# Reordering the first conv half's last taps against the second half's first taps, and moving the second half's LayerNorm, pool and pointwise stages earlier in the value-projection jobs

A Trainium2 kernel in raw Bass, reviewed for correctness before it was run.

## The reference

~~~python
import jax, jax.numpy as jnp
from jax import lax
import numpy as np
D_MODEL = 1024
BATCH = 1
SEQ = 1024
DEPTH = 1
CHUNK = 64
Q_BLOCK = 2 * CHUNK
D_MIX = D_MODEL
D_CONV = D_MIX // 4
D_POOL = D_MIX // 4
D_ATTN = D_MIX // 2
N_HEADS = 8
HEAD_DIM = D_ATTN // N_HEADS
CONV_K = 31
POOL_WINDOWS = (2, 4, 8, 16)
N_POOL_GROUPS = len(POOL_WINDOWS)
POOL_GROUP = D_POOL // N_POOL_GROUPS
D_FF = ((8 * D_MODEL // 3 + 127) // 128) * 128
FFN_CONV_K = 3
D_IN = 2 * D_CONV + D_POOL + 3 * D_ATTN
EPS = 1e-6
kernel_name = "hybrid_conv_pool_stickbreak_block"
def rmsnorm(x, g):
    xf = x.astype(jnp.float32)
    y = xf * lax.rsqrt(jnp.mean(xf * xf, axis=-1, keepdims=True) + EPS)
    return (y * g.astype(jnp.float32)).astype(x.dtype)
def layernorm(x, g, b):
    xf = x.astype(jnp.float32)
    mu = jnp.mean(xf, axis=-1, keepdims=True)
    var = jnp.mean(jnp.square(xf - mu), axis=-1, keepdims=True)
    y = (xf - mu) * lax.rsqrt(var + EPS)
    return (y * g.astype(jnp.float32) + b.astype(jnp.float32)).astype(x.dtype)
def causal_dwconv(x, w, b):
    k, c = w.shape
    y = lax.conv_general_dilated(
        x, w[:, None, :].astype(x.dtype), window_strides=(1,), padding=[(k - 1, 0)],
        dimension_numbers=("NWC", "WIO", "NWC"), feature_group_count=c)
    return y + b.astype(x.dtype)
def conformer_conv(a, gate, dw_w, dw_b, ln_g, ln_b, pw_w, pw_b):
    u = a * jax.nn.sigmoid(gate)
    u = causal_dwconv(u, dw_w, dw_b)
    u = jax.nn.silu(layernorm(u, ln_g, ln_b))
    return u @ pw_w + pw_b
def multiscale_pool(u, w, scale):
    b, s, _ = u.shape
    uf = u.astype(jnp.float32)
    cs = jnp.cumsum(uf, axis=1)
    count = jnp.arange(1, s + 1, dtype=jnp.float32)[None, :, None]
    groups = []
    for g, win in enumerate(POOL_WINDOWS):
        sl = slice(g * POOL_GROUP, (g + 1) * POOL_GROUP)
        c = cs[..., sl]
        lag = jnp.pad(c, ((0, 0), (win, 0), (0, 0)))[:, :s]
        groups.append((c - lag) / jnp.minimum(count, float(win)) - uf[..., sl])
    p = jnp.stack(groups, axis=2).astype(u.dtype)
    y = jnp.einsum("bsgc,gcd->bsgd", p, w).reshape(b, s, D_POOL)
    return y * scale
def stick_breaking_attention(q, k, v):
    s_len = q.shape[2]
    scale = HEAD_DIM ** -0.5
    outs = []
    for i0 in range(0, s_len, Q_BLOCK):
        kv = i0 + Q_BLOCK
        z = jnp.einsum("bhqd,bhkd->bhqk", q[:, :, i0:kv], k[:, :, :kv]).astype(jnp.float32) * scale
        t_pos = i0 + jnp.arange(Q_BLOCK)[:, None]
        s_pos = jnp.arange(kv)[None, :]
        mask = s_pos < t_pos
        log_keep = jnp.where(mask, jax.nn.log_sigmoid(-z), 0.0)
        log_stick = lax.cumsum(log_keep, axis=3, reverse=True) - log_keep
        a = jnp.where(mask, jnp.exp(jax.nn.log_sigmoid(z) + log_stick), 0.0)
        outs.append(jnp.einsum("bhqk,bhkd->bhqd", a.astype(v.dtype), v[:, :, :kv]))
    return jnp.concatenate(outs, axis=2)
def setup_inputs(seed: int = 0) -> dict:
    key = jax.random.key(seed)
    ks = jax.random.split(key, 20)
    f32 = jnp.float32
    nrm = lambda k, shape, s: jax.random.normal(k, shape, f32) * s
    return {
        "x": jax.random.normal(ks[0], (BATCH, SEQ, D_MODEL), f32),
        "norm1_g": 1.0 + nrm(ks[1], (DEPTH, D_MODEL), 0.05),
        "w_in": nrm(ks[2], (DEPTH, D_MODEL, D_IN), D_MODEL ** -0.5),
        "conv_dw_w": nrm(ks[3], (DEPTH, CONV_K, D_CONV), CONV_K ** -0.5),
        "conv_dw_b": nrm(ks[4], (DEPTH, D_CONV), 0.02),
        "conv_ln_g": 1.0 + nrm(ks[5], (DEPTH, D_CONV), 0.05),
        "conv_ln_b": nrm(ks[6], (DEPTH, D_CONV), 0.02),
        "conv_pw_w": nrm(ks[7], (DEPTH, D_CONV, D_CONV), D_CONV ** -0.5),
        "conv_pw_b": nrm(ks[8], (DEPTH, D_CONV), 0.02),
        "pool_w": nrm(ks[9], (DEPTH, N_POOL_GROUPS, POOL_GROUP, POOL_GROUP), POOL_GROUP ** -0.5),
        "pool_scale": 1.0 + nrm(ks[10], (DEPTH, D_POOL), 0.1),
        "w_out": nrm(ks[11], (DEPTH, D_MIX, D_MODEL), D_MIX ** -0.5),
        "norm2_g": 1.0 + nrm(ks[12], (DEPTH, D_MODEL), 0.05),
        "ffn_up": nrm(ks[13], (DEPTH, D_MODEL, 2 * D_FF), D_MODEL ** -0.5),
        "ffn_dw_w": nrm(ks[14], (DEPTH, FFN_CONV_K, D_FF), FFN_CONV_K ** -0.5),
        "ffn_dw_b": nrm(ks[15], (DEPTH, D_FF), 0.02),
        "ffn_down": nrm(ks[16], (DEPTH, D_FF, D_MODEL), D_FF ** -0.5),
        "final_g": 1.0 + nrm(ks[17], (D_MODEL,), 0.05),
    }
def reference(x, norm1_g, w_in, conv_dw_w, conv_dw_b, conv_ln_g, conv_ln_b, conv_pw_w,
              conv_pw_b, pool_w, pool_scale, w_out, norm2_g, ffn_up, ffn_dw_w, ffn_dw_b,
              ffn_down, final_g):
    b, s, _ = x.shape
    split_at = np.cumsum([D_CONV, D_CONV, D_POOL, D_ATTN, D_ATTN]).tolist()
    for l in range(DEPTH):
        h = rmsnorm(x, norm1_g[l])
        proj = h @ w_in[l]
        c_a, c_g, p_in, q, k, v = jnp.split(proj, split_at, axis=-1)
        y_conv = conformer_conv(c_a, c_g, conv_dw_w[l], conv_dw_b[l], conv_ln_g[l],
                                conv_ln_b[l], conv_pw_w[l], conv_pw_b[l])
        y_pool = multiscale_pool(p_in, pool_w[l], pool_scale[l])
        heads = lambda t: t.reshape(b, s, N_HEADS, HEAD_DIM).transpose(0, 2, 1, 3)
        y_attn = stick_breaking_attention(heads(q), heads(k), heads(v))
        y_attn = y_attn.transpose(0, 2, 1, 3).reshape(b, s, D_ATTN)
        mix = jnp.concatenate([y_conv, y_pool, y_attn], axis=-1)
        x = x + mix @ w_out[l]
        h2 = rmsnorm(x, norm2_g[l])
        val, gate = jnp.split(h2 @ ffn_up[l], 2, axis=-1)
        gate = jax.nn.gelu(causal_dwconv(gate, ffn_dw_w[l], ffn_dw_b[l]), approximate=False)
        x = x + (val * gate) @ ffn_down[l]
    return rmsnorm(x, final_g)
_drawn_inputs = setup_inputs
def setup_inputs(seed=0):
    import zlib
    import numpy as np
    out = dict(_drawn_inputs(seed))
    spreads = {}
    factors = {'conv_dw_b': 5.548,
     'conv_ln_g': 3.306,
     'conv_ln_b': 8.0,
     'conv_pw_b': 6.597,
     'ffn_dw_b': 5.833}
    for name, (base, spread) in spreads.items():
        noise = np.random.default_rng([zlib.crc32(name.encode()), seed]).standard_normal(out[name].shape)
        drawn = base * np.exp(spread * noise) if base else spread * noise
        out[name] = __import__('jax').numpy.asarray(drawn.astype(out[name].dtype))
    for name, factor in factors.items():
        out[name] = (out[name] * factor).astype(out[name].dtype)
    return out
~~~

## The kernel before

This version passed the check below.

Parts that the change does not touch are left out, as marked.

~~~python
from contextlib import ExitStack
import concourse.bass as bass
from concourse import mybir
F32 = mybir.dt.float32
F32R = mybir.dt.float32r
ALU = mybir.AluOpType
ACT = mybir.ActivationFunctionType
P = 128
S = 1024
D = 1024
KT = D // P
TT = S // P
CH = 512
UC = 256
UW = KT * UC
HEADS = 8
PAIRS = HEADS // 2
DH = 64
CONV_K = 31
POOL_WINDOWS = (2, 4, 8, 16)
PAD = max(POOL_WINDOWS)
D_CONV = 256
D_FF = 2816
FT = D_FF // P
NG = FT // 2
EPS = 1e-6
MASK = -float(2 ** 17)
SCALE = DH ** -0.5
VEC = {}
_at = 0
for _name, _n in (("g1", KT), ("g2", KT), ("conv_w", 2 * CONV_K), ("conv_b", 2), ("ln_g", 2), ("ln_b", 2),
                  ("pw_b", 2), ("pool_scale", 2), ("inv_win", 2), ("count_fix", 2 * PAD),
                  ("ffn_w", 3 * FT), ("ffn_b", FT)):
    VEC[_name] = _at
    _at += _n
NVEC = _at
U_GATE, U_A, U_POOL, U_QK0, U_V0, U_V1 = 0, 1, 2, 3, 4, 5
U_QK = U_V1
U_OUT = U_QK + PAIRS
U_FFN_GATE0, U_FFN_VAL0 = U_OUT + 4, U_OUT + 5
U_FFN = U_FFN_VAL0 + 1
NUNITS = U_FFN + 3 * (NG - 1) + 1
J_MIX = U_OUT + 2
NMIXJ = 4
# ... lines 45 to 47 left out
J_FFN = J_FFN_VAL0 + 1
J_DOWN_LAST = J_FFN + 3 * (NG - 1)
PJ_POOL = 8
PJ_QK0 = PJ_POOL + 4
CONV_JOBS = ((0, 0), (1, 0), (0, 1), (1, 1))
PJ_V = PJ_QK0 + 4
PJ_LOOP = PJ_V + 2 * TT
PJ_OUT = PJ_LOOP + 4 * (PAIRS - 1)
# ... lines 56 to 63 left out
TAKE = [3 * S] + [S * (st % 3) for st in range(2 * TT - 1)]
# ... lines 65 to 70 left out
def build(nc, x, vec, units, conv_pw, pool_bd, final_g, out):
    qk_dram = nc.dram_tensor("qk_scratch", [PAIRS, 2, P, 2, S], F32).ap()
    v_dram = nc.dram_tensor("v_scratch", [TT, P, HEADS, 2 * DH], F32).ap()
    mix_dram = nc.dram_tensor("mix_scratch", [KT, P, S], F32).ap()
    x_tiles = x.rearrange("b (t p) d -> p (b t) d", p=P)
    out_tiles = out.rearrange("b (t p) d -> (b t) p d", p=P)
    with ExitStack() as ctx:
        def sem(name):
            return ctx.enter_context(nc.semaphore(name))
        def sb(where, name, shape, dt=F32):
            return where.enter_context(nc.sbuf_tensor(name, shape, dt))
        psum = ctx.enter_context(nc.psum_tensor("psum", [P, 8, CH], F32))
# ... lines 83 to 96 left out
        with ExitStack() as mixers:
# ... lines 98 to 104 left out
            with ExitStack() as first:
# ... lines 106 to 115 left out
                pw_lo = sb(first, "pw_lo", [P, 2, D_CONV], F32R)
                conv_u = sb(first, "conv_u", [P, 2, CONV_K - 1 + S])
                ln_root = sb(first, "ln_root", [P, S])
                ln_rstd = sb(first, "ln_rstd", [P, S])
                conv_acc = sb(first, "conv_acc", [P, 2, S])
                mm_hi = sb(first, "mm_hi", [P, 2, S], F32R)
                mm_lo = sb(first, "mm_lo", [P, 2, S], F32R)
                sig_gate = sb(first, "sig_gate", [P, 2, S])
            with ExitStack() as attention:
                qs = [sb(attention, f"qs{a}", [P, S], F32R) for a in range(2)]
# ... lines 126 to 143 left out
        names = """consts_loaded small_loaded const_set masks_ready squared var_ready root_ready act_step dve_step
            pool_step rows_scaled tr_ready norm_hi norm_lo stage_loaded split_hi split_lo job_ready
            small_hi small_lo padded pool_mean pool_hi pool_lo pool_mm pool_out
            ln_hi ln_lo ln_sum ln_centred ln_sq_hi ln_sq_lo ln_var ln_rooted ln_scaled ln_affine
            swish_done swish_hi swish_lo pw_mm pw_out pool_written mix_written v_hi nat_hi nat_lo
            scores_ready scores_read stick_done tr_at_ready at_hi_done at_lo_done av_done low_copied
# ... lines 150 to 267 left out
        def _(pool):
# ... lines 269 to 284 left out
            pool.wait_ge(s["squared"], TT)
            nc.gpsimd.memset(conv_u[:, :, 0:CONV_K - 1], 0.0).then_inc(s["padded"], 1)
            nc.gpsimd.memset(ones_r[:].bitcast(F32), 1.0).then_inc(s["padded"], 1)
            pool.wait_ge(s["norm_lo"], 2 * KT)
# ... lines 289 to 333 left out
            for i in range(2):
                pool.dma_start(mix_dram[i], sig_gate[:, i, :]).then_inc(s["mix_written"], 16)
            pool.wait_ge(s["mix_written"], 32)
            for b in range(2):
# ... lines 338 to 347 left out
        def _(pe):
# ... lines 349 to 353 left out
                    if n % 16 >= 4:
                        pe.wait_ge(s["norm_lo"], n - 3)
                    for q in range(4):
                        last = nc.tensor.transpose(bank[4 + k % 4][:, q * P:(q + 1) * P],
                                                   src[:, (4 * h if r == 0 else 0) + q, k * P:(k + 1) * P], ident[:])
                    last.then_inc(s["tr_ready"], 1)
            def products(out, w, a, k, first, last):
                for n, (lhs, rhs) in enumerate(((w[0], a[0]), (w[0], a[1]), (w[1], a[0]))):
                    ins = nc.tensor.matmul(out, lhs, rhs, start=(first and n == 0), stop=(last and n == 2))
                return ins
            def weight_pair(slot, k, i):
                return [w[slot][:, k, i * P:(i + 1) * P] for w in (w_hi, w_lo)]
            def act_pair(k, c):
                return [t[:, k, c * CH:(c + 1) * CH] for t in (act_hi, act_lo)]
            def project(out, slot, q):
                for k in range(KT):
                    ins = products(out, weight_pair(slot, k, q % 2), act_pair(k, q // 2), k, k == 0, k == KT - 1)
                return ins
            def token_rows(out, slot, t):
                for k in range(KT):
                    a = [x_[:, k, t * P:(t + 1) * P] for x_ in (act_hi, act_lo)]
                    w = [w_[slot][:, k, :] for w_ in (w_hi, w_lo)]
                    ins = products(out, a, w, k, k == 0, k == KT - 1)
                return ins
            def channel_sums(b, c, name):
                for n in range(4):
                    src = (mm_hi, mm_lo)[n % 2]
                    ins = nc.tensor.matmul(bank[b], ones_r[:], src[:, n // 2, c * CH:(c + 1) * CH],
                                           start=(n == 0), stop=(n == 3))
                ins.then_inc(s[name], 1)
            def pointwise(c):
                pe.wait_ge(s["swish_lo"], 2 * c + 2)
                if c == 1:
                    pe.wait_ge(s["pool_out"], 2)
                for m in range(2):
                    for k in range(2):
                        ins = products(bank[6 + m], [w[:, k, m * P:(m + 1) * P] for w in (pw_hi, pw_lo)],
                                       [t[:, k, c * CH:(c + 1) * CH] for t in (mm_hi, mm_lo)], k, k == 0, k == 1)
                    ins.then_inc(s["pw_mm"], 1)
            pe.wait_ge(s["masks_ready"], 3)
            norm_transposes(0, 0)
            units_first = {0: U_GATE, 1: U_A, PJ_POOL: U_POOL, PJ_QK0: U_QK0, PJ_V: U_V0, PJ_V + TT: U_V1}
            for j in range(PJ_LOOP):
                if j in units_first:
                    pe.wait_ge(s["split_lo"], units_first[j] + 1)
                if j == 0:
                    pe.wait_ge(s["norm_lo"], KT)
                if j == 4:
                    pe.wait_ge(s["norm_lo"], 2 * KT)
                if PJ_V <= j < PJ_V + 4:
                    pe.wait_ge(s["nat_lo"], j - PJ_V + 1)
                elif j >= 4:
                    pe.wait_ge(job_read[j % 4], j // 4 - (j > PJ_V))
                if j < PJ_POOL:
                    kind, i = CONV_JOBS[j % 4]
                    ins = project(bank[j % 4], kind, i + 2 * (j // 4))
                elif j < PJ_V:
                    ins = project(bank[j % 4], (j - PJ_POOL) // 4, j % 4)
                else:
                    ins = token_rows(bank[j % 4][:, 0:UC], (j - PJ_V) // TT, (j - PJ_V) % TT)
                ins.then_inc(s["job_ready"], 1)
                if j in (1, 2):
                    norm_transposes(0, 1, range(4 * (j - 1), 4 * j))
                for c, after in enumerate((PJ_QK0 + 1, PJ_V + 8)):
                    if j == after:
                        pe.wait_ge(s["padded"], 2)
                        pe.wait_ge(s["ln_lo"], 2 * c + 2)
                        if c == 1:
                            pe.wait_ge(s["pool_out"], 3)
                        channel_sums(4, c, "ln_sum")
                for c, after in enumerate((PJ_QK0 + 3, PJ_V + 10)):
                    if j == after:
                        pe.wait_ge(s["ln_sq_lo"], 2 * c + 2)
                        if c == 1:
                            pe.wait_ge(s["pool_out"], 4)
                        channel_sums(5, c, "ln_var")
                if j == PJ_V + 4:
                    pointwise(0)
                if j == PJ_V + 6:
                    pe.wait_ge(s["pool_lo"], 4)
                    pe.wait_ge(s["small_lo"], 2)
                    pe.wait_ge(s["pw_out"], 2)
                    for n in range(4):
                        i = n % 2
                        ins = products(bank[(6, 7, 4, 5)[n]], (pb_hi[:, i, :], pb_lo[:, i, :]), pool_parts(n), 0,
                                       True, True)
                        ins.then_inc(s["pool_mm"], 1)
                if j == PJ_V + 14:
                    pointwise(1)
            def scores(p, st):
                a, i = st // 8, st % 8
                if i % 4 == 0:
                    pe.wait_ge(qk_loaded[a][i // 4], p * 64 + 64)
                for u, (c0, n) in enumerate(score_units(i)):
                    idx = unit_index(a, i, u)
                    pe.wait_ge(s["scores_read"], p * 24 + (idx + 1))
                    out = bank[idx % 3]
                    for hl in range(2):
                        if hl == 1 and c0 + n == max(P * (i + 1), 256):
                            m0 = P if i == 0 else 0
                            nc.tensor.matmul(out[:, n - 256:n], ident_r[:], mask[:, m0:m0 + 256],
                                             start=False, stop=False)
                        ins = nc.tensor.matmul(out[:, 0:n], qs[a][:, i * P:(i + 1) * P], ks[a][:, hl, c0:c0 + n],
                                               start=(hl == 0), stop=(hl == 1))
                    ins.then_inc(s["scores_ready"], 1)
            def weight_transposes(p, st):
                a, i = st // 8, st % 8
                pe.wait_ge(s["stick_done"], p * 16 + (st + 1))
                for u, slots in enumerate(slot_groups(i)):
                    idx = unit_index(a, i, u)
                    pe.wait_ge(s["at_lo_done"], p * 24 + (idx + 1))
                    for n, slot in enumerate(slots):
                        b = 2 * (i // 2) + 1 - slot
                        ins = nc.tensor.transpose(bank[3 + idx % 2][:, n * P:(n + 1) * P],
                                                  take[:, TAKE[st] + b * P:TAKE[st] + (b + 1) * P], ident[:])
                    ins.then_inc(s["tr_at_ready"], 1)
            def values(p, c):
                a, j = c // 4, c % 4
                if j == 0:
                    pe.wait_ge(v_loaded[a], p * 16 + 16)
                pe.wait_ge(s["at_lo_done"], p * 24 + (unit_index(a, 2 * j + 1, len(slot_groups(2 * j + 1)) - 1) + 3))
                pe.wait_ge(s["mix_added"], p * 8 + (c + 1))
                for slot in range(2 * j + 2):
                    for t in (at_hi, at_lo):
                        ins = nc.tensor.matmul(bank[5][:, 0:2 * P], vs[a][:, 2 * j + 1 - slot, :], t[:, j % 2, slot, :],
                                               start=(slot == 0 and t is at_hi),
                                               stop=(slot == 2 * j + 1 and t is at_lo))
                ins.then_inc(s["av_done"], 1)
            def next_rows(p, v):
                at = 8 * (v - 2)
                q = at // 24
                if at == 0:
                    pe.wait_ge(s["split_lo"], p + (U_QK + 2))
                if at % 24 == 0:
                    pe.wait_ge(s["nat_lo"], p * 4 + (4 + q - 1))
                for m in range(at % 24, at % 24 + 8):
                    k, n = m // 3, m % 3
                    w, t = weight_pair(0, k, q % 2), act_pair(k, q // 2)
                    ins = nc.tensor.matmul(bank[6 + q % 2], w[n // 2], t[n % 2], start=(m == 0), stop=(m == 23))
                if m == 23:
                    ins.then_inc(s["job_ready"], 1)
            def out_bank(m):
                return bank[6 + m] if m < 2 else bank[(m - 2) % 4]
            def out_products(m, ks):
                for k in ks:
                    t, slot = m % TT, (m // TT) % 2
                    ins = products(out_bank(m)[:, 0:UC], [x_[:, k, t * P:(t + 1) * P] for x_ in (act_hi, act_lo)],
                                   [w_[slot][:, k, :] for w_ in (w_hi, w_lo)], k, k == 0, k == KT - 1)
                return ins
            def early_output(v):
                if v == 10:
# ... lines 505 to 585 left out
        def _(act):
# ... lines 587 to 632 left out
            def gates(c, tiles=range(2)):
                for i in tiles:
                    nc.scalar.activation(sig_gate[:, i, c * CH:(c + 1) * CH], job(4 * c + 2 * i),
                                         ACT.Sigmoid).then_inc(job_read[2 * i], 1)
            gates(0, [0])
# ... lines 638 to 652 left out
            def rows_high(pair, q):
                first = isinstance(pair, int)
                act.wait_ge(s["job_ready"], PJ_QK0 + q + 1 if first else pair * 4 + (PJ_LOOP - 4 + q + 1))
                if not first or q > 1:
                    act.wait_ge(nat_written[q % 2], pair * 32 + 16 * (q // 2))
                src = bank[q] if first else bank[6 + q % 2]
                nc.scalar.activation(nat[:, q % 2, 0, :], src, ACT.Copy).then_inc(s["nat_hi"], 1)
            def tiles(c):
                return [(2 * c + i, i, slice(c * CH, (c + 1) * CH)) for i in range(2)]
            def ln_high(c):
                for n, i, t in tiles(c):
                    act.wait_ge(conv_tap[i], CONV_K * (c + 1))
                    nc.scalar.activation(mm_hi[:, i, t], conv_acc[:, i, t], ACT.Copy).then_inc(s["ln_hi"], 1)
            def ln_squares(c):
                for n, i, t in tiles(c):
                    act.wait_ge(s["ln_centred"], n + 1)
                    own.done(nc.scalar.activation(sig_gate[:, i, t], conv_acc[:, i, t], ACT.Square))
                    nc.scalar.activation(mm_hi[:, i, t], sig_gate[:, i, t], ACT.Copy).then_inc(s["ln_sq_hi"], 1)
            def ln_roots(c):
                act.wait_ge(s["ln_var"], c + 1)
                nc.scalar.activation(ln_root[:, c * CH:(c + 1) * CH], bank[5], ACT.Sqrt, scale=1.0 / D_CONV,
                                     bias=eps[:]).then_inc(s["ln_rooted"], 1)
            def swish_parts(c):
                for n, i, t in tiles(c):
                    act.wait_ge(s["ln_scaled"], n + 1)
                    nc.scalar.activation(conv_u[:, i, t], conv_acc[:, i, t], ACT.Sigmoid, scale=vcol("ln_g", i),
                                         bias=vcol("ln_b", i)).then_inc(s["ln_affine"], 1)
                    nc.scalar.activation(sig_gate[:, i, t], conv_acc[:, i, t], ACT.Identity, scale=vcol("ln_g", i),
                                         bias=vcol("ln_b", i)).then_inc(s["ln_affine"], 1)
            def swish_high(c):
                for n, i, t in tiles(c):
                    act.wait_ge(s["swish_done"], n + 1)
                    nc.scalar.activation(mm_hi[:, i, t], conv_acc[:, i, t], ACT.Copy).then_inc(s["swish_hi"], 1)
            def conv_out(c):
                for n, m, t in tiles(c):
                    act.wait_ge(s["pw_mm"], n + 1)
                    nc.scalar.activation(sig_gate[:, m, t], bank[6 + m], ACT.Identity,
                                         bias=vcol("pw_b", m)).then_inc(s["pw_out"], 1)
            ln_high(0)
            rows_high(0, 0)
            rows_high(0, 1)
            ln_squares(0)
            rows_high(0, 2)
            rows_high(0, 3)
            act.wait_ge(s["masks_ready"], 3)
            ln_roots(0)
            split_high(U_V1, flat(w_hi[1]))
            swish_parts(0)
            swish_high(0)
            def write_values(n):
                j = PJ_V + n
                act.wait_ge(job_read[j % 4], j // 4)
                half, t = n // TT, n % TT
                act.dma_start(v_dram[t, :, 4 * half:4 * half + 4, :],
                              v_nat[:, n % 2].rearrange("p h l c -> p h (l c)").bitcast(F32)
                              ).then_inc(v_written[n % 2], 16)
            for n in range(2 * TT):
                j = PJ_V + n
                act.wait_ge(s["job_ready"], j + 1)
                if n >= 2:
                    act.wait_ge(v_written[n % 2], 16 * (n // 2))
                nc.scalar.activation(v_nat[:, n % 2, :, 0, :], bank[j % 4][:, 0:UC].rearrange("p (h c) -> p h c", h=4),
                                     ACT.Copy).then_inc(s["v_hi"], 1)
                if n > 0:
                    write_values(n - 1)
                if n == 3:
                    act.wait_ge(s["pool_mean"], 2)
                    for b in range(2):
                        act.wait_ge(nat_written[b], 32)
                    for m in range(4):
                        i, t0 = m % 2, PAD + (m // 2) * CH
                        nc.scalar.activation(pool_parts(m)[0], win_b[:, i, t0:t0 + CH],
                                             ACT.Copy).then_inc(s["pool_hi"], 1)
                if n == 4:
                    conv_out(0)
                if n == 7:
                    for m in range(4):
                        act.wait_ge(s["pool_mm"], m + 1)
                        i, t0 = m % 2, PAD + (m // 2) * CH
                        nc.scalar.activation(pool_in[:, i, t0:t0 + CH], bank[(6, 7, 4, 5)[m]], ACT.Copy,
                                             scale=vcol("pool_scale", i)).then_inc(s["pool_out"], 1)
                if n == 7:
                    ln_high(1)
                if n == 8:
                    ln_squares(1)
                if n == 10:
                    ln_roots(1)
                if n == 11:
                    swish_parts(1)
                if n == 12:
                    swish_high(1)
                if n == 14:
                    split_high(U_QK + 1, flat(w_hi[0]))
                    conv_out(1)
            write_values(2 * TT - 1)
            def squeeze(p, st, first_pair=False):
                a, i = st // 8, st % 8
                prev = take_before(st)
                if not (first_pair and prev < 0):
                    x = prev % 16
                    act.wait_ge(s["tr_at_ready"], p * 24 + (unit_index(x // 8, x % 8, len(slot_groups(x % 8)) - 1) + 2
                                                            - (24 if prev < 0 else 0)))
                if not (first_pair and st < 2):
                    act.wait_ge(s["stick_done"], p * 16 + (st - 1))
                for u, (c0, n) in enumerate(score_units(i)):
                    idx = unit_index(a, i, u)
                    n = min(n, P * (i + 1) - c0)
                    act.wait_ge(s["scores_ready"], p * 24 + (idx + 1))
                    nc.scalar.activation(take[:, TAKE[st] + c0:TAKE[st] + c0 + n], bank[idx % 3][:, 0:n], ACT.Sigmoid, scale=SCALE)
                    nc.scalar.activation(keep[:, st % 2, c0:c0 + n], bank[idx % 3][:, 0:n], ACT.Sigmoid,
                                         scale=-SCALE).then_inc(s["scores_read"], 1)
            def weights_high(p, st):
                a, i = st // 8, st % 8
                j = i // 2
                act.wait_ge(s["av_done"], p * 8 + (4 * a + j + 1))
                for u, slots in enumerate(slot_groups(i)):
                    idx = unit_index(a, i, u)
                    act.wait_ge(s["tr_at_ready"], p * 24 + (idx + 2))
                    nc.scalar.activation(at_hi[:, j % 2, slots[0]:slots[-1] + 1, (i % 2) * P:(i % 2 + 1) * P],
                                         bank[3 + idx % 2][:, 0:P * len(slots)].rearrange("p (s t) -> p s t", t=P),
                                         ACT.Copy).then_inc(s["at_hi_done"], 1)
            def copy_low(p, c):
                a = c // 4
                act.wait_ge(s["av_done"], p * 8 + (c + 3))
                act.wait_ge(s["mix_added"], p * 8 + (c + 1))
                nc.scalar.activation(low_half[DH * a:DH * (a + 1), :], bank[5][DH:P, 0:2 * P],
                                     ACT.Copy).then_inc(s["low_copied"], 1)
            def mix_high(m):
                n = 2 if m < NMIXJ - 1 else 1
                split_high(J_MIX + m, act_hi[:, 2 * m:2 * m + n, :],
                           stage[:, 0:n * S].rearrange("p (n t) -> p n t", n=n))
            def step(p, v, last=False, first_pair=False):
                if not last or v + 2 < 16:
                    squeeze(p + (v + 2) // 16, (v + 2) % 16, first_pair)
                weights_high(p + v // 16, v % 16)
                if v % 2 == 1 and v > 1:
                    copy_low(p, (v - 3) // 2)
                if not last and v in (4, 7, 10, 13):
                    rows_high(p + 1, (4, 7, 10, 13).index(v))
                if not last and v == 15:
                    split_high(p + (U_QK + 2), flat(w_hi[0]))
                if last and v == 2:
                    split_high(U_OUT + 1, flat(w_hi[1]))
                if last and v in (4, 6, 9, 11):
                    mix_high((4, 6, 9, 11).index(v))
            squeeze(0, 0, first_pair=True)
            squeeze(0, 1, first_pair=True)
            act.wait_ge(s["const_set"], 2)
            step(0, 0, first_pair=True)
            step(0, 1, first_pair=True)
            with act.Fori(0, PAIRS - 1) as p:
                for v in range(2, 18):
                    step(p, v)
            for v in range(2, 16):
                step(PAIRS - 1, v, last=True)
# ... lines 808 to 858 left out
        def _(dve):
# ... lines 860 to 896 left out
            def gated_linear(c, i):
                dve.wait_ge(job_read[2 * i], c + 1)
                dve.wait_ge(s["job_ready"], 4 * c + 2 * i + 1 + 1)
                tt(conv_u[:, i, CONV_K - 1 + c * CH:CONV_K - 1 + (c + 1) * CH], bank[2 * i + 1],
                   sig_gate[:, i, c * CH:(c + 1) * CH], ALU.mult).then_inc(job_read[2 * i + 1], 1)
            taps_left = [[list(range(CONV_K)) for i in range(2)] for c in range(2)]
            def conv_taps(c, count, tiles=(0, 1)):
                for n in range(count):
                    i = tiles[n % len(tiles)]
                    if not taps_left[c][i]:
                        i = 1 - i
                    if not taps_left[c][i]:
                        return
                    k = taps_left[c][i].pop(0)
                    rows, w = conv_u[:, i, c * CH + k:(c + 1) * CH + k], vcol("conv_w", i * CONV_K + k)
                    acc = conv_acc[:, i, c * CH:(c + 1) * CH]
                    if k == 0:
                        dve.wait_ge(job_read[2 * i + 1], c + 1)
                        ins = tsc(acc, rows, w, vcol("conv_b", i), ALU.mult, ALU.add)
                    else:
                        dve.wait_ge(conv_tap[i], CONV_K * c + k)
                        ins = stt(acc, rows, w, acc, ALU.mult, ALU.add)
                    ins.then_inc(conv_tap[i], 1)
            def rows_low(pair, q):
                dve.wait_ge(s["nat_hi"], pair * 4 + (q + 1))
                src = bank[q] if isinstance(pair, int) else bank[6 + q % 2]
                tt(nat[:, q % 2, 1, :], src, nat[:, q % 2, 0, :].bitcast(F32), ALU.subtract).then_inc(s["nat_lo"], 1)
            def tiles(c):
                return [(2 * c + i, i, slice(c * CH, (c + 1) * CH)) for i in range(2)]
            def low_of(c, name_in, name_out, src):
                for n, i, t in tiles(c):
                    dve.wait_ge(s[name_in], n + 1)
                    tt(mm_lo[:, i, t], src[:, i, t], mm_hi[:, i, t].bitcast(F32), ALU.subtract).then_inc(s[name_out], 1)
            def ln_centre(c):
                dve.wait_ge(s["ln_sum"], c + 1)
                for n, i, t in tiles(c):
                    a = conv_acc[:, i, t]
                    stt(a, bank[4], -1.0 / D_CONV, a, ALU.mult, ALU.add).then_inc(s["ln_centred"], 1)
            def ln_scale(c):
                half = slice(c * CH, (c + 1) * CH)
                dve.wait_ge(s["ln_rooted"], c + 1)
                own.done(nc.vector.reciprocal(ln_rstd[:, half], ln_root[:, half]))
                for n, i, t in tiles(c):
                    tt(conv_acc[:, i, t], conv_acc[:, i, t], ln_rstd[:, t], ALU.mult).then_inc(s["ln_scaled"], 1)
            def swish(c):
                for n, i, t in tiles(c):
                    dve.wait_ge(s["ln_affine"], 2 * n + 2)
                    tt(conv_acc[:, i, t], sig_gate[:, i, t], conv_u[:, i, t], ALU.mult).then_inc(s["swish_done"], 1)
            norm_x(0)
            dve.wait_ge(s["consts_loaded"], 16)
            split_unit_low(U_GATE, 0)
            norm_low(0, 0, "g1")
            mean_squares(8, range(4, 8))
            split_unit_low(U_A, 1)
            norm_x(1)
            dve.wait_ge(s["padded"], 1)
            gated_linear(0, 0)
            norm_low(0, 1, "g1", range(0, 4))
            conv_taps(0, 5, (0,))
            norm_low(0, 1, "g1", range(4, 8))
            conv_taps(0, 3, (0,))
            gated_linear(0, 1)
            conv_taps(0, 4)
            for n, (f, hi, lo) in enumerate(((pw_f, pw_hi, pw_lo), (pb_f, pb_hi, pb_lo))):
                dve.wait_ge(s["small_hi"], n + 1)
                tt(lo[:], f[:], hi[:].bitcast(F32), ALU.subtract).then_inc(s["small_lo"], 1)
            conv_taps(0, 12)
            gated_linear(1, 0)
            conv_taps(0, 8)
            split_unit_low(U_POOL, 0)
            gated_linear(1, 1)
            conv_taps(0, 2)
            split_unit_low(U_QK0, 1)
            conv_taps(0, 62)
            conv_taps(1, 10)
            split_unit_low(U_V0, 0)
            low_of(0, "ln_hi", "ln_lo", conv_acc)
            rows_low(0, 0)
            conv_taps(1, 4)
            rows_low(0, 1)
            ln_centre(0)
            conv_taps(1, 4)
            low_of(0, "ln_sq_hi", "ln_sq_lo", sig_gate)
            conv_taps(1, 3)
            rows_low(0, 2)
            conv_taps(1, 6)
            rows_low(0, 3)
            ln_scale(0)
            split_unit_low(U_V1, 1)
            swish(0)
            conv_taps(1, 3)
            low_of(0, "swish_hi", "swish_lo", conv_acc)
            for n in range(2 * TT):
                j = PJ_V + n
                dve.wait_ge(s["v_hi"], n + 1)
                tt(v_nat[:, n % 2, :, 1, :], bank[j % 4][:, 0:UC].rearrange("p (h c) -> p h c", h=4),
                   v_nat[:, n % 2, :, 0, :].bitcast(F32), ALU.subtract).then_inc(job_read[j % 4], 1)
                conv_taps(1, 6)
                if n == 7:
                    low_of(1, "ln_hi", "ln_lo", conv_acc)
                if n == 8:
                    ln_centre(1)
                if n == 9:
                    low_of(1, "ln_sq_hi", "ln_sq_lo", sig_gate)
                if n == 10:
                    ln_scale(1)
                if n == 12:
                    swish(1)
                    low_of(1, "swish_hi", "swish_lo", conv_acc)
                if n == 14:
                    split_unit_low(U_QK + 1, 0)
            def stick(p, st):
                a, i = st // 8, st % 8
                n = P * (i + 1)
                dve.wait_ge(s["scores_read"], p * 24 + (unit_index(a, i, len(score_units(i)) - 1) + 4))
                back = keep[:, st % 2, 0:n][:, ::-1]
                own.done(nc.vector.tensor_tensor_scan(back, back, back, 1.0, ALU.mult, ALU.bypass))
                rows = take[:, TAKE[st]:TAKE[st] + n - 1]
                tt(rows, rows, keep[:, st % 2, 1:n],
                   ALU.mult).then_inc(s["stick_done"], 1)
            def weights_low(p, st):
                a, i = st // 8, st % 8
                j = i // 2
                for u, slots in enumerate(slot_groups(i)):
                    idx = unit_index(a, i, u)
                    dve.wait_ge(s["at_hi_done"], p * 24 + (idx + 1))
                    where = (slice(None), j % 2, slice(slots[0], slots[-1] + 1), slice((i % 2) * P, (i % 2 + 1) * P))
                    tt(at_lo[where], bank[3 + idx % 2][:, 0:P * len(slots)].rearrange("p (s t) -> p s t", t=P),
                       at_hi[where].bitcast(F32), ALU.subtract).then_inc(s["at_lo_done"], 1)
            def add_low(p, c):
                a, j = c // 4, c % 4
                dve.wait_ge(s["low_copied"], p * 8 + (c + 1))
                if c == 0:
                    dve.wait_ge(s["mix_written"], p * 16 + 16 * 2)
                rows = slice(DH * a, DH * (a + 1))
                tt(mix_pair[rows, 2 * P * j:2 * P * (j + 1)], bank[5][0:DH, 0:2 * P], low_half[rows, :],
                   ALU.add).then_inc(s["mix_added"], 1)
            def mix_low(m):
                n = 2 if m < NMIXJ - 1 else 1
                split_low(J_MIX + m, act_lo[:, 2 * m:2 * m + n, :], act_hi[:, 2 * m:2 * m + n, :],
                          stage[:, 0:n * S].rearrange("p (n t) -> p n t", n=n))
            def step(p, v, last=False):
                if not last or v + 1 < 16:
                    stick(p + (v + 1) // 16, (v + 1) % 16)
                weights_low(p + v // 16, v % 16)
                if v % 2 == 1 and v > 1:
                    add_low(p, (v - 3) // 2)
                if not last and v in (4, 7, 10, 13):
                    rows_low(p + 1, (4, 7, 10, 13).index(v))
                if not last and v == 15:
                    split_unit_low(p + (U_QK + 2), 0)
                if last and v == 2:
                    split_unit_low(U_OUT + 1, 1)
                if last and v in (4, 6, 9, 11):
                    mix_low((4, 6, 9, 11).index(v))
            stick(0, 0)
            step(0, 0)
            step(0, 1)
            dve.wait_ge(s["mix_written"], 16 * 2)
            with dve.Fori(0, PAIRS - 1) as p:
                own.enter(p, 16)
                for v in range(2, 18):
                    step(p, v)
                own.leave(PAIRS - 1)
            for v in range(2, 16):
                step(PAIRS - 1, v, last=True)
            add_low(PAIRS - 1, 7)
            dve.wait_ge(s["mix7_hi"], 1)
            tt(act_lo[:, KT - 1, :], mix_pair[:], act_hi[:, KT - 1, :].bitcast(F32), ALU.subtract).then_inc(s["mix7_lo"], 1)
            for m in range(4 * TT):
                n, t = m // TT, m % TT
                if m == TT:
                    split_unit_low(J_OUT2, 0)
# ... lines 1070 to 1158 left out
def kernel(x, norm1_g, w_in, conv_dw_w, conv_dw_b, conv_ln_g, conv_ln_b, conv_pw_w, conv_pw_b, pool_w, pool_scale,
# ... lines 1160 to 1195 left out
    args = [nc.dram_tensor(n, a.shape, mybir.dt.from_np(a.dtype), kind="ExternalInput").ap() for n, a in arrays.items()]
    out = nc.dram_tensor("out", (1, S, D), F32, kind="ExternalOutput").ap()
# ... lines 1198 to 1200 left out
~~~

## The change

The change shortens the front phase by pulling the second half's LayerNorm, swish, pointwise and pool stages about one value job earlier on TensorE, ScalarE and VectorE together. On VectorE it also alternates the last taps of conv tile 1 in the first half with the first taps of tile 0 in the second half. Two dependent accumulations of one tile then no longer stand back to back, and each tap's wait on its predecessor is hidden. A mop-up call afterwards issues whatever taps of the first half are left.

~~~diff
--- before.py
+++ after.py
@@ -413,33 +413,33 @@
                     ins = token_rows(bank[j % 4][:, 0:UC], (j - PJ_V) // TT, (j - PJ_V) % TT)
                 ins.then_inc(s["job_ready"], 1)
                 if j in (1, 2):
                     norm_transposes(0, 1, range(4 * (j - 1), 4 * j))
-                for c, after in enumerate((PJ_QK0 + 1, PJ_V + 8)):
+                for c, after in enumerate((PJ_QK0 + 2, PJ_V + 7)):
                     if j == after:
                         pe.wait_ge(s["padded"], 2)
                         pe.wait_ge(s["ln_lo"], 2 * c + 2)
                         if c == 1:
                             pe.wait_ge(s["pool_out"], 3)
                         channel_sums(4, c, "ln_sum")
-                for c, after in enumerate((PJ_QK0 + 3, PJ_V + 10)):
+                for c, after in enumerate((PJ_QK0 + 3, PJ_V + 9)):
                     if j == after:
                         pe.wait_ge(s["ln_sq_lo"], 2 * c + 2)
                         if c == 1:
                             pe.wait_ge(s["pool_out"], 4)
                         channel_sums(5, c, "ln_var")
                 if j == PJ_V + 4:
                     pointwise(0)
-                if j == PJ_V + 6:
+                if j == PJ_V + 5:
                     pe.wait_ge(s["pool_lo"], 4)
                     pe.wait_ge(s["small_lo"], 2)
                     pe.wait_ge(s["pw_out"], 2)
                     for n in range(4):
                         i = n % 2
                         ins = products(bank[(6, 7, 4, 5)[n]], (pb_hi[:, i, :], pb_lo[:, i, :]), pool_parts(n), 0,
                                        True, True)
                         ins.then_inc(s["pool_mm"], 1)
-                if j == PJ_V + 14:
+                if j == PJ_V + 13:
                     pointwise(1)
             def scores(p, st):
                 a, i = st // 8, st % 8
                 if i % 4 == 0:
@@ -714,9 +714,9 @@
                 nc.scalar.activation(v_nat[:, n % 2, :, 0, :], bank[j % 4][:, 0:UC].rearrange("p (h c) -> p h c", h=4),
                                      ACT.Copy).then_inc(s["v_hi"], 1)
                 if n > 0:
                     write_values(n - 1)
-                if n == 3:
+                if n == 2:
                     act.wait_ge(s["pool_mean"], 2)
                     for b in range(2):
                         act.wait_ge(nat_written[b], 32)
                     for m in range(4):
@@ -724,25 +724,24 @@
                         nc.scalar.activation(pool_parts(m)[0], win_b[:, i, t0:t0 + CH],
                                              ACT.Copy).then_inc(s["pool_hi"], 1)
                 if n == 4:
                     conv_out(0)
-                if n == 7:
+                if n == 6:
                     for m in range(4):
                         act.wait_ge(s["pool_mm"], m + 1)
                         i, t0 = m % 2, PAD + (m // 2) * CH
                         nc.scalar.activation(pool_in[:, i, t0:t0 + CH], bank[(6, 7, 4, 5)[m]], ACT.Copy,
                                              scale=vcol("pool_scale", i)).then_inc(s["pool_out"], 1)
+                    ln_high(1)
                 if n == 7:
-                    ln_high(1)
-                if n == 8:
                     ln_squares(1)
+                if n == 9:
+                    ln_roots(1)
                 if n == 10:
-                    ln_roots(1)
+                    swish_parts(1)
                 if n == 11:
-                    swish_parts(1)
-                if n == 12:
                     swish_high(1)
-                if n == 14:
+                if n == 13:
                     split_high(U_QK + 1, flat(w_hi[0]))
                     conv_out(1)
             write_values(2 * TT - 1)
             def squeeze(p, st, first_pair=False):
@@ -966,10 +965,13 @@
             split_unit_low(U_POOL, 0)
             gated_linear(1, 1)
             conv_taps(0, 2)
             split_unit_low(U_QK0, 1)
-            conv_taps(0, 62)
-            conv_taps(1, 10)
+            conv_taps(0, 18)
+            for n in range(8):
+                conv_taps(0, 1, (1,))
+                conv_taps(1, 1, (0,))
+            conv_taps(0, 2 * CONV_K)
             split_unit_low(U_V0, 0)
             low_of(0, "ln_hi", "ln_lo", conv_acc)
             rows_low(0, 0)
             conv_taps(1, 4)
@@ -991,20 +993,20 @@
                 dve.wait_ge(s["v_hi"], n + 1)
                 tt(v_nat[:, n % 2, :, 1, :], bank[j % 4][:, 0:UC].rearrange("p (h c) -> p h c", h=4),
                    v_nat[:, n % 2, :, 0, :].bitcast(F32), ALU.subtract).then_inc(job_read[j % 4], 1)
                 conv_taps(1, 6)
+                if n == 6:
+                    low_of(1, "ln_hi", "ln_lo", conv_acc)
                 if n == 7:
-                    low_of(1, "ln_hi", "ln_lo", conv_acc)
+                    ln_centre(1)
                 if n == 8:
-                    ln_centre(1)
+                    low_of(1, "ln_sq_hi", "ln_sq_lo", sig_gate)
                 if n == 9:
-                    low_of(1, "ln_sq_hi", "ln_sq_lo", sig_gate)
-                if n == 10:
                     ln_scale(1)
-                if n == 12:
+                if n == 11:
                     swish(1)
                     low_of(1, "swish_hi", "swish_lo", conv_acc)
-                if n == 14:
+                if n == 13:
                     split_unit_low(U_QK + 1, 0)
             def stick(p, st):
                 a, i = st // 8, st % 8
                 n = P * (i + 1)
~~~

## The check

The check is the build for the chip, then a run in the instruction-level simulator with its race detector on. The run must end, and the outputs must be finite and agree with the reference within bounds. The ways it can end:

A. it passes
B. a data race: two accesses to the same memory (SBUF, PSUM or DRAM) that nothing orders, a PSUM bank conflict among them
C. a semaphore race: a wait that different increments can meet, or an increment or clear that is not ordered with a wait and can change what the wait sees
D. deadlock or hang: instructions wait on each other for ever, whether the build finds the cycle, the simulator stops, or the run times out
E. NaN or inf turns up in an output or on the way
F. wrong values: finite, but they differ from the reference by more than the check allows
G. a read of memory that was never written or still holds another tile's data, or an access out of bounds
H. the build refuses the kernel: no space, an operand or instruction that the hardware rules do not allow, or a check of the builder such as low-precision accumulation
I. the chip stops the program with an error

## The review, before the run

**Conv taps on VectorE (highest risk).** Every tap increments `conv_tap[i]`. Every tap with k > 0 first executes `dve.wait_ge(conv_tap[i], CONV_K * c + k)`. One semaphore serves both halves of a tile, so the second half's thresholds assume that all 31 first-half taps of that tile were issued earlier.

The old code ensured this with `conv_taps(0, 62)` before any `conv_taps(1, ...)`. The new code has to ensure it by counting.

First-half taps issued before the interleave:

| Call | Tile 0 total | Tile 1 total |
|---|---|---|
| `conv_taps(0, 5, (0,))` | 5 | 0 |
| `conv_taps(0, 3, (0,))` | 8 | 0 |
| `conv_taps(0, 4)` | 10 | 2 |
| `conv_taps(0, 12)` | 16 | 8 |
| `conv_taps(0, 8)` | 20 | 12 |
| `conv_taps(0, 2)` | 21 | 13 |
| `conv_taps(0, 18)` | 30 | 22 |

Tile 0 still owes tap 30 when the loop starts. The loop names tile 1 for half 0 and tile 0 for half 1:

- Trip 0 issues tile 1 tap 22, then half 1, tile 0, k = 0. That tap waits only on `job_read[1] >= 2`, which `gated_linear(1, 0)` meets. It raises `conv_tap[0]` from 30 to 31.
- Trip 1 issues tile 1 tap 23, then half 1, tile 0, k = 1. That tap waits for `conv_tap[0] >= 31 + 1 = 32`. Only 31 increments have been issued.

The missing increment belongs to half 0, tile 0, k = 30. It is issued by `conv_taps(0, 2 * CONV_K)`, after the loop on the same in-order engine. No visible code on another engine increments `conv_tap`. A hidden pre-increment would also break the exact predecessor waits of the old version. VectorE therefore waits for ever. A count of 20 would have given 31 and 23, leaving exactly the eight tile 1 taps that the loop issues.

**Would something else report first?** ScalarE's `ln_high(0)` waits for `conv_tap[0] >= 31`, and the half-1 tap satisfies it wrongly. ScalarE then reads `conv_acc[:, 0, 0:CH]` without tap 30. The last executed write there, tap 29, is ordered before that increment, and the half-1 tap writes the other columns. Tap 30 never runs, so there is no conflicting access to report. ScalarE then stops on `conv_tap[1] >= 31`, which has reached 24. TensorE starves on `ln_lo`. The wrong values cannot reach an output.

**Moved stages, supposing the taps were right:**

- After `PJ_QK0 + 2`, `ln_sum` for half 0 needs `ln_lo >= 2`. VectorE produces that before `rows_low(0, 0)`. `ln_var` follows after job 15. No cycle.
- Pool matmuls after job 21 wait for `pw_out >= 2`, which ScalarE gives at n = 4 from `pointwise(0)` after job 20. Banks 6 and 7 are therefore drained, and banks 4 and 5 were read before `swish_lo`. Safe.
- `ln_high(1)` at n = 6 needs 62 taps per tile. With 8 + 20 second-half taps before the value loop and six per trip, the last 34 finish in trip n = 5. Safe.
- `ln_sum` for half 1 after job 23 waits for `pool_out >= 3` (bank 4). `ln_var` after job 25 waits for `pool_out >= 4` (bank 5). ScalarE drains both at n = 6. Safe.
- `ln_centre(1)` at n = 7, squares at 7 and 8, roots and scale at 9, swish at 10 and 11 each wait on a stage whose producer comes earlier. No cycle.
- `pointwise(1)` after job 29 waits for `swish_lo >= 4` (n = 11). `conv_out(1)` at n = 13 follows it. Safe.
- The `U_QK + 1` split at n = 13 overwrites weight slot 0, last used by job 23. Safe.

Shapes, dtypes and rounding are unchanged, and no allocation changes.

The place that deserves the least trust is `conv_taps(0, 18)` with the eight-trip loop after it.

Chances: A 2%, B 2%, C 2%, D 91%, E 0.5%, F 1%, G 0.5%, H 0.5%, I 0.5%.

Forecast: D

## The result

The version deadlocked.

~~~text
DeadlockException: Deadlock detected!
simulate(): machine quiescent with 59 timeline(s) still parked — deadlock:
  core 0 I-363: parked on SemWait { wait: SyncWait { sync_type: semaphore, id: 145, ant_name: Some("nat_lo"), wait_mode: sem_ge_imm, wait_value: Some(1), wait_reg: None }, receive_overhead_ns: 8 }
  core 0 I-3943: parked on SemWait { wait: SyncWait { sync_type: semaphore, id: 187, ant_name: Some("conv_tap1"), wait_mode: sem_ge_imm, wait_value: Some(31), wait_reg: None }, receive_overhead_ns: 8 }
  core 0 I-3945: parked on DeviceAcquire { device: Engine { engine: Activation, component: WAIT_STAGE }, role: OTHER, parts: DeviceParts { mask: 65535, mode: 0 } }
  core 0 I-3947: parked on DeviceAcquire { device: Engine { engine: Activation, component: WAIT_STAGE }, role: OTHER, parts: DeviceParts { mask: 65535, mode: 0 } }
  core 0 I-3949: parked on DeviceAcquire { device: Engine { engine: Activation, component: WAIT_STAGE }, role: OTHER, parts: DeviceParts { mask: 65535, mode: 0 } }
  core 0 I-3951: parked on DeviceAcquire { device: Engine { engine: Activation, component: WAIT_STAGE }, role: OTHER, parts: DeviceParts { mask: 65535, mode: 0 } }
  core 0 I-3953: parked on DeviceAcquire { device: Engine { engine: Activation, component: WAIT_STAGE }, role: OTHER, parts: DeviceParts { mask: 65535, mode: 0 } }
  core 0 I-3955: parked on DeviceAcquire { device: Engine { engine: Activation, component: WAIT_STAGE }, role: OTHER, parts: DeviceParts { mask: 65535, mode: 0 } }
  core 0 I-3957: parked on DeviceAcquire { device: Engine { engine: Activation, component: WAIT_STAGE }, role: OTHER, parts: DeviceParts { mask: 65535, mode: 0 } }
  core 0 I-5099: parked on SemWait { wait: SyncWait { sync_type: semaphore, id: 186, ant_name: Some("conv_tap0"), wait_mode: sem_ge_imm, wait_value: Some(32), wait_reg: None }, receive_overhead_ns: 7 }
  core 0 I-5101: parked on DeviceAcquire { device: Engine { engine: DVE, component: WAIT_STAGE }, role: OTHER, parts: DeviceParts { mask: 65535, mode: 0 } }
  core 0 I-5103: parked on DeviceAcquire { device: Engine { engine: DVE, component: WAIT_STAGE }, role: OTHER, parts: DeviceParts { mask: 65535, mode: 0 } }
  core 0 I-5105: parked on DeviceAcquire { device: Engine { engine: DVE, component: WAIT_STAGE }, role: OTHER, parts: DeviceParts { mask: 65535, mode: 0 } }
  core 0 I-5107: parked on DeviceAcquire { device: Engine { engine: DVE, component: WAIT_STAGE }, role: OTHER, parts: DeviceParts { mask: 65535, mode: 0 } }
[cut]
~~~

## The repair

A later version passed the same check. Against the failing version:

~~~diff
--- before.py
+++ after.py
@@ -960,19 +960,19 @@
                 dve.wait_ge(s["small_hi"], n + 1)
                 tt(lo[:], f[:], hi[:].bitcast(F32), ALU.subtract).then_inc(s["small_lo"], 1)
             conv_taps(0, 12)
             gated_linear(1, 0)
             conv_taps(0, 8)
             split_unit_low(U_POOL, 0)
             gated_linear(1, 1)
             conv_taps(0, 2)
             split_unit_low(U_QK0, 1)
-            conv_taps(0, 18)
+            conv_taps(0, 20)
             for n in range(8):
                 conv_taps(0, 1, (1,))
                 conv_taps(1, 1, (0,))
             conv_taps(0, 2 * CONV_K)
             split_unit_low(U_V0, 0)
             low_of(0, "ln_hi", "ln_lo", conv_acc)
             rows_low(0, 0)
             conv_taps(1, 4)
             rows_low(0, 1)
~~~

## Why

**The cause.** The old VectorE code called `conv_taps(0, 62)` before any second-half tap, so the first half was always complete. The change replaced it with `conv_taps(0, 18)`, an eight-trip interleave and a mop-up call. The count 18 leaves one first-half tap of tile 0 unissued when the interleave starts.

**The count.** In the calls counted here, taps go to the tiles in turn, except where the call names a tile. As (tile 0, tile 1) totals of the first half:

- `conv_taps(0, 5, (0,))` gives (5, 0), and `conv_taps(0, 3, (0,))` gives (8, 0).
- The calls with 4, 12, 8 and 2 give (10, 2), (16, 8), (20, 12) and (21, 13).
- `conv_taps(0, 18)` adds nine to each and gives (30, 22).

Each tile has `CONV_K` = 31 taps. Tile 0 still owes k = 30, and the loop never names that tile for half 0: it calls `conv_taps(0, 1, (1,))` and `conv_taps(1, 1, (0,))`.

**Order of events on VectorE.**

- Trip 0 issues half 0, tile 1, k = 22, then half 1, tile 0, k = 0. A k = 0 tap waits on `job_read` but not on `conv_tap`, so it runs and raises `conv_tap[0]` from 30 to 31.
- Trip 1 issues half 0, tile 1, k = 23, which brings `conv_tap[1]` to 24. It then reaches half 1, tile 0, k = 1.
- That tap executes `dve.wait_ge(conv_tap[i], CONV_K * c + k)` with 31 + 1 = 32. The value is 31.

In code order the waiter is that k = 1 tap, inside the loop. The missing increment belongs to half 0, tile 0, k = 30, which only `conv_taps(0, 2 * CONV_K)` after the loop would issue. Waiter and holder are on the same in-order engine, so VectorE waits for an instruction behind itself.

**The message.** I-5099 is parked on `conv_tap0` with `wait_value: Some(32)`, which is this wait. The lines after it on `engine: DVE, component: WAIT_STAGE` are queued behind it.

I-3943 is parked on `conv_tap1` at 31. It is followed by lines parked on the Activation engine's wait stage, and the value and engine fit tile 1 of `ln_high(0)`. That function waits for tile 0 first, so ScalarE got past `conv_tap[0]` >= 31. The 31st increment was the second half's k = 0 tap, so the threshold was met without tap 30.

The first line waits for `nat_lo` >= 1. `rows_low(0, 0)` raises it, and that call stands after the blocked place in the VectorE code.

**The repair.** It changes only `conv_taps(0, 18)` to `conv_taps(0, 20)`. Twenty taps in turn give (31, 23). Tile 0's first half is complete, and each of its second-half taps with k > 0 waits for exactly the 31 + k increments issued before it. Tile 1 has eight taps left, one for each trip. The mop-up call then finds both lists empty and returns.

This cures the fault: the first half's sum is whole, and `ln_high(0)`'s threshold again means what it says. The moved ScalarE, TensorE and VectorE stages stay as the change wrote them and the repaired version passes, so they have nothing to do with the deadlock.

**Not settled.** Of the 59 parked timelines, 14 are printed. The engine that owns I-363 is not named. TensorE does not fit, because its `ln_lo` wait at job `PJ_QK0 + 2` comes before its `nat_lo` wait at job `PJ_V`, and `ln_lo` is also produced after VectorE's blocked place. Where TensorE itself stopped is not printed.

## On a chip

The chip would hang too: the needed increment stands behind its own wait, and the Trainium skill's page "PSUM — Partial Sum Buffer" says that VectorE's queue is strict FIFO. The Trainium skill's page "Debugging Trainium Hangs" lists unsatisfiable semaphore waits as a cause of hangs, which end in an execution timeout. The kernel was not run on a chip here.

## The review in hindsight

The forecast was right, and so was the cause. The step that decided it was the running table of taps per tile, ending in "Tile 0 still owes tap 30 when the loop starts". From there the review derived the wait for 32 against a count of 31, which is what I-5099 reports.

It also said that ScalarE would pass the tile 0 threshold wrongly and stop on `conv_tap[1] >= 31`, and I-3943 agrees. It named 20 as the count that fits the loop, which is the repair that passed.

The statement that TensorE starves on `ln_lo` follows from code order, but the printed part of the message neither confirms nor denies it. The `nat_lo` wait that heads the message was not foretold. It is a consequence of the same stop and does not weaken the argument.

## What to carry to other kernels

When one counting semaphore serves two phases and its count runs on from the first into the second, the thresholds of the second phase assume that every increment of the first has been issued before them. If a change interleaves the phases, add up the issues per semaphore, call by call, up to the first interleaved instruction. A mop-up call after the interleave does not help when the missing increment stands behind the wait on the same in-order engine. Check other engines' waits on that semaphore as well, since an increment from the wrong phase can satisfy them early.
